# A change to a kernel

A Trainium2 kernel in raw Bass. Each change is traced through the code before it is run; then its result is given, and at the end why.

## The inputs

From the reference program:

~~~python
D_MODEL = 1024
BATCH = 1
SEQ = 512
DEPTH = 2
DEC_BATCH = 1
DEC_SEQ = 512
PAST_LEN = 128
GRID_W = 64
EPS = 1e-6
MLA_HEADS = 8
QK_NOPE = 64
QK_ROPE = 32
V_DIM = 64
Q_LORA = 256
KV_LORA = 256
ROPE_THETA = 10000.0
ATTN_BLOCK = 128
MLA_WIDTH = MLA_HEADS * V_DIM
NA_HEADS = 8
NA_DIM = 64
NA_WIN_H = 8
NA_WIN_W = 16
NA_WIDTH = NA_HEADS * NA_DIM
MIX0_WIDTH = MLA_WIDTH + NA_WIDTH
IN0_SIZES = (Q_LORA, KV_LORA, QK_ROPE, NA_WIDTH, NA_WIDTH, NA_WIDTH, MIX0_WIDTH)
IN0_WIDTH = sum(IN0_SIZES)
ML_HEADS = 4
ML_INNER = 2 * D_MODEL
ML_DIM = ML_INNER // ML_HEADS
ML_CONV = 5
QKV_BLOCK = 4
QKV_NB = ML_INNER // QKV_BLOCK
ML_CHUNK = 128
N_EVEN = (DEPTH + 1) // 2
N_ODD = DEPTH // 2
kernel_name = 'hybrid_mla_natten_mlstm_encoder'
~~~

The reference program's inputs, by name, type and shape:

~~~text
x_prompt: float32 [1, 512, 1024]
x_sample: float32 [1, 512, 1024]
c_prompt: float32 [1, 1024]
c_sample: float32 [1, 1024]
g_norm: float32 [2, 1024]
w_ada: float32 [2, 1024, 3072]
b_ada: float32 [2, 3072]
g_final: float32 [1024]
w_in0: float32 [1, 1024, 3104]
g_qlat: float32 [1, 256]
g_kvlat: float32 [1, 256]
w_uq: float32 [1, 256, 768]
w_ukv: float32 [1, 256, 1024]
na_rpb: float32 [1, 8, 15, 31]
w_out0: float32 [1, 1024, 1024]
w_in1: float32 [1, 1024, 4096]
conv_w: float32 [1, 5, 2048]
conv_b: float32 [1, 2048]
w_q: float32 [1, 512, 4, 4]
w_k: float32 [1, 512, 4, 4]
w_v: float32 [1, 512, 4, 4]
w_gate: float32 [1, 6144, 16]
b_gate: float32 [1, 16]
g_mh: float32 [1, 2048]
skip: float32 [1, 2048]
w_out1: float32 [1, 2048, 1024]
~~~

## The kernel

This version passes the check below. Parts that the changes do not touch are left out, as marked.

~~~python
from collections import namedtuple
import concourse.bass as bass
from concourse import mybir
F32 = mybir.dt.float32
F32R = mybir.dt.float32r
ALU = mybir.AluOpType
ACT = mybir.ActivationFunctionType
AX = mybir.AxisListType
P = 128
D = 1024
T = 512
G = 2
DC = D // P
TM = T // P
# ... lines 15 to 30 left out
RPB_R, RPB_C = 15, 31
HALF_W = GRID_W // 8
BLK_W = GRID_W // TM
VA = dict(c=(0, 16), gn=(16, 32), bada=(32, 80), gfin=(80, 88), gq=(88, 90), gkv=(90, 92), convb=(92, 108))
# ... lines 35 to 44 left out
B_LAT, B_NAQK, B_NAV, B_KR = 0, 4, 12, 16
B_GATE, B_OUT0 = 17, 25
N_ZEARLY = 3
# ... lines 48 to 51 left out
PER_GROUP = dict(
# ... lines 53 to 56 left out
    g_s=16, g_skx=16, g_t=16, g_tr=16, g_u=16, g_v=16, g_vf=16, g_vh=16, g_xh=16, g_xs=16, h_hi=16, h_lo=16, h_scaled=16,
    kr_done=1, lat_add=2, lat_ln=2, lat_ms=2, lat_ready=4, lat_rstd=2, lat_sq=4, ln_done=1, ms_full=2, naqk_hi=8, naqk_lo=8, nav_full=4, nav_out=4,
# ... lines 59 to 62 left out
Group = namedtuple("Group", "a_sync a_gpsimd a_tensor a_scalar a_vector e_sync e_gpsimd e_tensor e_scalar e_vector act_split dve_split stream_weights"
                           " dve_h act_h n_square n_gpsimd n_tensor n_rstd fin_tensor fin_rstd fin_scale fin_out")
# ... lines 65 to 71 stand in the diff
    x_kept = nc.dram_tensor("x_kept", (P, DC * T), F32, kind="Internal").ap()
    t2_masked = nc.dram_tensor("t2_masked", (HEADS, P, T), F32, kind="Internal").ap()
    sems = {}
    def sem(name):
        if name not in sems:
            sems[name] = nc.alloc_semaphore(name)
        return sems[name]
# ... lines 79 to 81 left out
    def take(n, at=None):
        lo = free[0] if at is None else at
        if at is None:
            free[0] += (n + 7) // 8 * 8
        assert lo + n <= 53200, (lo, n)
        return nc.alloc_sbuf_tensor_at(f"at_{lo}_{n}", [P, n], F32, offset=arena_at + 4 * lo)[:, :]
    def chunks(ap, w):
        return ap.rearrange("p (c w) -> p c w", w=w)
    def take_r(name, n, at=None):
        lo = free[0] if at is None else at
# ... lines 92 to 99 left out
    ident = cst("ident")
    vecA, vecB = take(P), take(P)
    mod = take(2 * 24 * G).rearrange("p (l c g) -> p l c g", l=2, g=G)
    scl = take(2 * DC * G).rearrange("p (l c g) -> p l c g", l=2, g=G)
    siluc = take(DC * G)
# ... lines 105 to 110 left out
    xT_lo = free[0]
    xT = chunks(take(DC * T), T)
    htmp_lo = free[0]
    htmp = chunks(take(2 * T), T)
    rstd_lo = free[0]
# ... lines 116 to 120 left out
    acc_lo = free[0]
    acc = take(T)
    LAYER = free[0]
# ... lines 124 to 127 left out
    ada_w = [take(4 * T, at=LAYER + n * T) for n in (12, 16, 20, 24, 36, 40, 44, 48)]
# ... lines 129 to 139 left out
    K0, V0 = Q0 + 8 * T, Q0 + 16 * T
# ... lines 141 to 156 left out
    PT = [take(2 * T, at=at) for at in (V0 + 4 * T, V0 + 6 * T, N0 + 16 * T, N0 + 18 * T)]
    sg_new = chunks(take(2 * T, at=V0), T)
    sg0 = chunks(take(2 * T, at=htmp_lo), T)
    otmp = [take(T, at=rstd_lo), take(T, at=acc_lo)]
# ... lines 161 to 166 left out
    vmla = by_token(V0)
    T2raw = chunks(take(T, at=N0 + 16 * T), T // 2)
    T2new = chunks(take(2 * T, at=N0 + 17 * T), T)
    qcat = chunks(take(8 * T, at=Q0), T)
    kcat = chunks(take(8 * T, at=K0), T)
# ... lines 172 to 180 stand in the diff
    x_next = chunks(take(DC * T, at=V0 + T), T)
    y_rstd = take(T, at=V0)
    lnl = chunks(take(2 * T, at=V0 + 4 * T), T)
    lrs = chunks(take(2 * T, at=V0 + 6 * T), T)
    free[0] = V0 + 8 * T
# ... lines 186 to 213 left out
    g_rows = [take(T, at=L1 + (16 + n) * T) for n in range(4)] + [take(T, at=rstd_lo), take(T, at=htmp_lo)]
    free[0] = acc_lo
# ... lines 216 to 222 left out
    def ps(n):
        return PS[n // 2][:, n % 2 * T:n % 2 * T + T]
    def ps2(n):
        return PS[n][:, :]
    def va(name, n=0):
        return vecA[:, VA[name][0] + n:VA[name][0] + n + 1]
# ... lines 229 to 281 stand in the diff
    F_LATE = FOLDS[-1]
    def p_sync(sp):
        sp.dma_start(rows, rows_in.rearrange("(s p) w -> p s w", p=P)).then_inc(sem("p_rows"), 16)
        sp.dma_start(const[:, 0:CONST_EARLY], const_in[:, 0:CONST_EARLY]).then_inc(sem("p_rows"), 16)
        sp.dma_start(fold_src, fold_in).then_inc(sem("p_raw"), 16)
# ... lines 287 to 295 stand in the diff
        def fold(c):
            if c == 0:
# ... lines 298 to 305 left out
            pe.transpose(b[:, P:2 * P], X[:, 2, c], ident)
# ... lines 307 to 310 left out
        def busy(n):
            for _ in range(n):
                pe.matmul(ps(4), Weff[:, 0:4], Weff[:, 0:16], start=True, stop=True)
        def dense():
            pe.matmul(ps(4), ident, fold_src[:, 0:T], start=True, stop=True)
        pe.wait_ge(sem("p_zero"), 2)
        busy(1)
        pe.wait_ge(sem("p_rows"), 32)
        pe.transpose(ps(0)[:, 0:P], rows[:, 0], ident)
        pe.transpose(ps(0)[:, P:2 * P], rows[:, 1], ident).then_inc(sem("p_vecT"), 1)
        busy(2)
# ... lines 322 to 329 stand in the diff
                fold(c)
                if c in DENSE_AFTER:
# ... lines 332 to 338 stand in the diff
        act.wait_ge(sem("p_vec"), 1)
        act.activation(siluc.rearrange("p (k g) -> p g k", g=G), vecA[:, 0:16].rearrange("p (g k) -> p g k", g=G), ACT.Silu)\
            .then_inc(sem("p_silu"), 1)
# ... lines 342 to 347 left out
        for c in range(DC):
            groups[0].act_h(act, 0, 0, h_A, which=(c,))
            if 2 <= c < 2 + IC - F_LATE:
# ... lines 351 to 353 left out
                act.activation(Gt[:, n], b[:, 0:P], ACT.Copy).then_inc(sem("p_kept"), 1)
                act.activation(BDv[:, n], b[:, P:2 * P], ACT.Copy).then_inc(sem("p_kept"), 1)
# ... lines 356 to 362 stand in the diff
        dve.tensor_copy(vecB, ps(0)[:, P:2 * P]).then_inc(sem("p_vec"), 1)
        blk = cst("blk").unsqueeze(2).to_broadcast([P, 32, 4])
        def expand(c):
            for w in range(3):
                a = Araw[:, w, c, :].unsqueeze(1).to_broadcast([P, 32, 4])
                dve.tensor_tensor(X[:, w, c, :].rearrange("p (n i) -> p n i", i=4), a, blk, ALU.mult).then_inc(sem("p_X"), 1)
# ... lines 369 to 377 left out
        dve.wait_ge(sem("p_zero"), 2)
        for c in range(6):
            expand(c)
        for c in range(F_LATE):
# ... lines 382 to 389 stand in the diff
    def by_col(ap):
# ... lines 391 to 415 left out
    def group(g):
        def at(name, n):
            return PER_GROUP[name] * g + n
        def wait_split(pe, b):
            pe.wait_ge(sem("w_lo"), at("w_lo", b + 1))
        def act_split(act, b):
# ... lines 422 to 428 left out
            act.activation(whi[:, n % PAIRS, :, cols], wring[:, n % SLOTS, :, cols], ACT.Copy).then_inc(sem("w_hi"), 1)
# ... lines 430 to 442 left out
        def stream_weights(sp, consumed_to):
            while streamed[0] < min(B_END * g + consumed_to + PAIRS + SLOTS, B_END * G):
# ... lines 445 to 447 left out
                sp.dma_start(wring[:, n % SLOTS], blocks_in[n % B_END].rearrange("p (k n) -> p k n", k=DC)).then_inc(sem(f"w_in{n % SLOTS}"), 16)
# ... lines 449 to 453 left out
        def pool_squares(pool, n, sqb):
            for c in range(DC if n == 2 and g < G - 1 else DC - 1):
# ... lines 456 to 458 left out
                else:
                    pool.wait_ge(sem("sq_added"), at("sq_added", (DC - 1) * (n - 1) + c))
                    pool.tensor_tensor(acc, acc, sqb[:, c % 2], ALU.add).then_inc(sem("sq_added"), 1)
# ... lines 462 to 466 left out
        def dve_h(dve, n, l, h, src, splits={}, which=range(DC + 1)):
            for c in which:
                if c in splits:
                    dve_split(dve, splits[c])
                if c < DC:
                    if c >= 2:
                        dve.wait_ge(sem("h_lo"), at("h_lo", DC * n + c - 1))
                    dve.scalar_tensor_tensor(htmp[:, c % 2], src[:, c], scl[:, l, c, g:g + 1], rstd, ALU.mult, ALU.mult)\
                        .then_inc(sem("h_scaled"), 1)
                if c >= 1:
                    k = c - 1
                    dve.wait_ge(sem("h_hi"), at("h_hi", DC * n + k + 1))
                    dve.scalar_tensor_tensor(h[1][:, k], htmp[:, k % 2], mod[:, l, k, g:g + 1], h[0][:, k].bitcast(F32),
                                             ALU.add, ALU.subtract).then_inc(sem("h_lo"), 1)
        def act_h(act, n, l, h, which=range(DC)):
            for c in which:
                act.wait_ge(sem("h_scaled"), at("h_scaled", DC * n + c + 1))
                act.activation(h[0][:, c], htmp[:, c % 2], ACT.Identity, bias=mod[:, l, c, g:g + 1]).then_inc(sem("h_hi"), 1)
        def pe_project_two(pe, b, outs, src, h_use):
            steps = [(e, k) for k in range(DC - 2) for e in range(2)] + [(0, DC - 2), (0, DC - 1), (1, DC - 2), (1, DC - 1)]
            for e, k in steps:
                if k == 0:
                    wait_split(pe, b + e)
                if e == 0:
                    pe.wait_ge(sem("h_lo"), at("h_lo", DC * h_use + k + 1))
# ... lines 492 to 508 left out
        def n_square(act, src, c):
            if c >= 2:
                act.wait_ge(sem("nx_add"), at("nx_add", c - 1))
            act.activation(nsq[:, c % 2], src[:, c], ACT.Square).then_inc(sem("nx_sq"), 1)
        def n_gpsimd(pool):
            for c in range(DC):
# ... lines 515 to 517 left out
                else:
                    pool.wait_ge(sem("nx_add"), at("nx_add", c))
                    pool.tensor_tensor(nacc, nacc, nsq[:, c % 2], ALU.add).then_inc(sem("nx_add"), 1)
# ... lines 521 to 523 left out
        def n_rstd(act, bank):
            act.preload_act_table_set("natural_log_exp_and_others")
            act.wait_ge(sem("nx_ms"), at("nx_ms", 1))
            act.activation(rstd, ps(bank), ACT.Ln, bias=cst("eps"), scale=1.0 / D).then_inc(sem("nx_ln"), 1)
# ... lines 528 to 538 left out
        def fin_rstd(act, bank):
            if g < G - 1:
                act.preload_act_table_set("natural_log_exp_and_others")
            act.wait_ge(sem("ms_full"), at("ms_full", 2))
            act.activation(y_rstd, ps(bank), ACT.Ln, bias=cst("eps"), scale=1.0 / D).then_inc(sem("fin_ms"), 1)
            act.wait_ge(sem("fin_ms"), at("fin_ms", 1))
            act.activation(y_rstd, y_rstd, ACT.Exp, scale=-0.5).then_inc(sem("fin_rs"), 1)
        def fin_scale(dve, j):
            dve.wait_ge(sem("fin_rs"), at("fin_rs", 1))
            dve.wait_ge(sem("x_gfin"), at("x_gfin", j + 1))
            dve.tensor_tensor(xT[:, j], xT[:, j], y_rstd, ALU.mult).then_inc(sem("fin_y"), 1)
        def fin_out(eng, j):
# ... lines 551 to 556 stand in the diff
                sp.dma_start(ukv, up_kv).then_inc(sem("up_in"), 16)
            def bias_tables(h):
                if h < HEADS:
                    if h >= 2:
                        sp.wait_ge(sem("t2_band"), at("t2_band", h - 1))
                    src = bass.AP(tensor=rpb_pad.tensor, offset=h * BLK_W * RPB_R * 2 * BLK_W,
                                  ap=[[2 * BLK_W, ROWS], [RPB_R * 2 * BLK_W, BLK_W], [1, T // 2]])
                    sp.dma_start(T2raw[:, h % 2], src).then_inc(sem(f"t2_raw{h % 2}"), 16)
# ... lines 565 to 567 left out
            for b in range(B_OUT0):
                if b == 1:
                    if g == 0:
                        sp.wait_ge(sem("p_fold"), IC)
                    else:
                        sp.wait_ge(sem("blk_done"), B_END * g + 1)
# ... lines 574 to 581 stand in the diff
                if b >= B_GATE:
                    c = b - B_GATE
# ... lines 584 to 589 left out
            stream_weights(sp, B_OUT0)
        def a_gpsimd(pool):
            def latent_squares():
                for n in range(2):
                    pool.wait_ge(sem("lat_sq"), at("lat_sq", 2 * (n + 1)))
                    pool.tensor_tensor(lsq[:, 2 * n], lsq[:, 2 * n], lsq[:, 2 * n + 1], ALU.add).then_inc(sem("lat_add"), 1)
            if g:
                latent_squares()
                return
            pool.wait_ge(sem("const_in"), 16)
# ... lines 600 to 605 stand in the diff
                pool.wait_ge(sem(f"t2_raw{h % 2}"), at(f"t2_raw{h % 2}", 16 * (h // 2 + 1)))
                if h:
# ... lines 608 to 610 left out
                wrap = t[:, :, HALF_W:HALF_W + BLK_W].unsqueeze(1).to_broadcast(parts)
                for o, v, mask in ((0, near, band), (T // 2, wrap, edge)):
# ... lines 613 to 618 stand in the diff
                    pe.wait_ge(sem("rstd_done"), at("rstd_done", 1))
                pe.wait_ge(sem("a_dve" if c % 2 else "a_act"), at("a_dve" if c % 2 else "a_act", 2 + c // 2 + 1))
                if c >= 2:
                    pe.wait_ge(sem("nav_out"), at("nav_out", c - 1))
                for m in range(TM):
                    last = pe.transpose(ps(7 if c % 2 else 4)[:, m * P:(m + 1) * P],
                                        navT[:, c % 2, m * P:(m + 1) * P], ident)
                last.then_inc(sem("nav_full"), 1)
            def bank_free(b):
                if b < B_NAQK:
                    pe.wait_ge(sem("a_dve" if b % 2 else "a_act"), at("a_dve" if b % 2 else "a_act", b // 2 + 1))
                elif b < B_NAV:
                    pe.wait_ge(sem("naqk_lo"), at("naqk_lo", b - B_NAQK + 1))
                elif b < B_KR:
                    pe.wait_ge(sem("a_dve" if b % 2 else "a_act"), at("a_dve" if b % 2 else "a_act", 2 + (b - B_NAV) // 2 + 1))
                elif b == B_KR:
                    pe.wait_ge(sem("kr_done"), at("kr_done", 1))
                else:
                    pe.wait_ge(sem("sg_done"), at("sg_done", b - B_GATE + 1))
            for b in range(B_OUT0):
# ... lines 639 to 654 left out
                if B_NAV + 2 <= b < B_NAV + 2 + TM:
                    token_major(b - 2 - B_NAV)
                if b == 0 and g:
                    pe.wait_ge(sem("h_lo"), at("h_lo", DC))
                if b == 0 and g == 0:
                    pe_project_two(pe, 0, (ps(0), ps(1)), h_A, 0)
                if b == B_KR:
# ... lines 662 to 676 stand in the diff
                    dve.wait_ge(sem("blk_done"), at("blk_done", b + 1))
                    dve.tensor_copy(lat[:, b], ps(b % 4)).then_inc(sem("a_dve"), 1)
                if b == B_NAV + 3:
                    for n, rs in enumerate((lrs[:, 0], lrs[:, 1])):
                        dve.wait_ge(sem("lat_rstd"), at("lat_rstd", n + 1))
                        for c in range(2):
                            dve.scalar_tensor_tensor(lat[:, 2 * n + c], lat[:, 2 * n + c],
                                                     va("gkv" if n else "gq", c), rs, ALU.mult, ALU.mult)\
                                .then_inc(sem("lat_ready"), 1)
                if B_NAV <= b < B_KR and b % 2:
                    dve.wait_ge(sem("blk_done"), at("blk_done", b + 1))
                    dve.tensor_copy(by_block(navT[:, (b - B_NAV) % 2]), in_blocks(ps(b % 4))).then_inc(sem("a_dve"), 1)
                if B_NAQK <= b < B_NAV:
# ... lines 690 to 692 left out
                    if n < 4:
                        for lo, hi, scores in zip(query_pieces(naq[1][:, n]), query_pieces(naq[0][:, n].bitcast(F32)), source_pieces(ps(b % 4))):
                            last = dve.scalar_tensor_tensor(lo, scores, NA_D ** -0.5, hi, ALU.mult, ALU.subtract)
                        last.then_inc(sem("naqk_lo"), 1)
# ... lines 697 to 703 stand in the diff
                        dve.wait_ge(sem("up_hi"), at("up_hi", 2 * (b - B_GATE - 1) + e + 1))
                        dve.tensor_tensor(up_pieces[n][2], up_pieces[n][0], up_pieces[n][1].bitcast(F32), ALU.subtract)\
# ... lines 706 to 720 stand in the diff
                act.activation(nav[:, :, 2 * c:2 * c + 2], ps(7 if c % 2 else 4).rearrange("p (m h d) -> p m h d", m=TM, h=2),
                               ACT.Copy).then_inc(sem("nav_out"), 1)
            for b in range(B_OUT0):
# ... lines 724 to 729 left out
                if b == B_NAV:
                    act.preload_act_table_set("natural_log_exp_and_others")
                    for n in range(2):
                        act.wait_ge(sem("lat_ms"), at("lat_ms", n + 1))
                        act.activation(lnl[:, n], ps(5 + n), ACT.Ln, bias=cst("eps"), scale=1.0 / LAT)\
                            .then_inc(sem("lat_ln"), 1)
                    for n in range(2):
                        act.wait_ge(sem("lat_ln"), at("lat_ln", n + 1))
                        act.activation(lrs[:, n], lnl[:, n], ACT.Exp, scale=-0.5).then_inc(sem("lat_rstd"), 1)
                if b < B_NAQK and b % 2 == 0:
                    act.wait_ge(sem("blk_done"), at("blk_done", b + 1))
                    act.activation(lat[:, b], ps(b % 4), ACT.Copy).then_inc(sem("a_act"), 1)
                if B_NAQK <= b < B_NAV:
# ... lines 743 to 748 left out
                    else:
                        act.activation(nak[0][:, n - 4], ps(b % 4), ACT.Copy).then_inc(sem("naqk_hi"), 1)
                if B_NAV <= b < B_KR and b % 2 == 0:
                    act.wait_ge(sem("blk_done"), at("blk_done", b + 1))
                    act.activation(by_block(navT[:, (b - B_NAV) % 2]), in_blocks(ps(b % 4)), ACT.Copy).then_inc(sem("a_act"), 1)
                if b == B_KR:
                    act.wait_ge(sem("blk_done"), at("blk_done", b + 1))
                    act.activation(kr[0:2 * ROPE], ps(b % 4)[0:2 * ROPE], ACT.Copy).then_inc(sem("kr_done"), 1)
                if b >= B_GATE:
                    c = b - B_GATE
                    act.wait_ge(sem("blk_done"), at("blk_done", b + 1))
                    if c == 0 and g:
                        act.wait_ge(sem("fin_y"), DC * g)
                    if c >= 2:
# ... lines 763 to 768 stand in the diff
                    if b == B_GATE:
                        act.wait_ge(sem("up_in"), at("up_in", 32))
# ... lines 771 to 778 stand in the diff
        J_KR, J_QPE, J_QN, J_QR, J_KN, J_END = 0, 1, 3, 7, 9, 13
# ... lines 780 to 785 stand in the diff
            for p in range(4):
                act.wait_ge(sem("b_full"), at("b_full", J_QN + p + 1))
                for e in range(2):
                    act.activation(qcat[0:64, 2 * p + e], b_bank(J_QN + p)[64 * e:64 * e + 64], ACT.Copy, scale=QS)\
                        .then_inc(sem("b_act"), 1)
            act.wait_ge(sem("b_rs"), at("b_rs", 1))
            for h in range(4, HEADS):
                lo = 32 * (h % 4)
                act.activation(qcat[64:96, h], t0[lo:lo + 32, 1], ACT.Copy).then_inc(sem("b_qr_act"), 1)
            for p in range(2, 4):
                act.wait_ge(sem("b_full"), at("b_full", J_KN + p + 1))
# ... lines 797 to 803 stand in the diff
                dve.wait_ge(sem("const_in"), 16)
                dve.wait_ge(sem("t2_out"), 16 * HEADS)
# ... lines 806 to 808 left out
            dve.tensor_tensor(t0[0:ROPE, 2], b_bank(J_KR)[ROPE:2 * ROPE], cst("cos")[ROPE:2 * ROPE], ALU.mult).then_inc(sem("b_kt"), 1)
            dve.tensor_tensor(t1[0:ROPE, 2], b_bank(J_KR)[0:ROPE], cst("sin", ROPE), ALU.mult).then_inc(sem("b_t1"), 1)
            dve.wait_ge(sem("b_t1"), at("b_t1", 1))
            dve.wait_ge(sem("b_kt"), at("b_kt", 1))
            dve.tensor_tensor(kcat[64:96, 0], t0[0:32, 2], t1[0:32, 2], ALU.add).then_inc(sem("b_kpe"), 1)
            for k in range(2):
                dve.wait_ge(sem("b_full"), at("b_full", J_QR + k + 1))
                dve.tensor_tensor(t1[:, k], b_bank(J_QR + k), cst("sin"), ALU.mult).then_inc(sem("b_t1"), 1)
                dve.wait_ge(sem("b_t1"), at("b_t1", 2 + k))
                dve.wait_ge(sem("b_t0"), at("b_t0", 1 + k))
                if k:
                    dve.tensor_tensor(t0[:, 1], t0[:, 1], t1[:, 1], ALU.add).then_inc(sem("b_rs"), 1)
                else:
                    for h in range(4):
                        lo = 32 * h
                        dve.tensor_tensor(qcat[64:96, h], t0[lo:lo + 32, 0], t1[lo:lo + 32, 0], ALU.add).then_inc(sem("b_qr"), 1)
# ... lines 825 to 829 left out
        def b_gpsimd(pool):
            for n in range(2):
                pool.wait_ge(sem(f"sg_out{n}"), at(f"sg_out{n}", 16 * (DC // 2)))
            for k in range(2):
                pool.wait_ge(sem("b_act"), at("b_act", k + 1))
                pool.tensor_tensor(t0[:, k], qpe[:, k], cst("cos"), ALU.mult).then_inc(sem("b_t0"), 1)
# ... lines 836 to 839 left out
        def b_tensor(pe):
            pe.wait_ge(sem("up_lo"), at("up_lo", 8))
            if g == 0:
# ... lines 843 to 850 stand in the diff
                    pe.wait_ge(sem("b_act"), at("b_act", 2 + 2 * (n - 4 - J_QN + 1)))
                elif n == 11:
# ... lines 853 to 860 left out
                else:
                    w, lo, c = (uq_r, 512 + (n - J_QPE) * P, 0) if n < J_QN else (uq_r, (n - J_QN) * P, 0) if n < J_QR \
# ... lines 863 to 879 left out
        def c_sync(sp):
# ... lines 881 to 895 left out
            sp.dma_start(xT, xs[g]).then_inc(sem("xT_in"), 16)
# ... lines 897 to 904 left out
        def c_tensor(pe):
# ... lines 906 to 952 left out
            NEAR = ((3, 0), (0, 0)), ((1, 1), (2, 0)), ((0, 1), (1, 0)), ((2, 1), (3, 1))
            def turn(j):
                pe.wait_ge(sem("c_nrm"), at("c_nrm", j + 1))
                for q in range(2):
# ... lines 957 to 961 left out
                    for s in (2 * q, 2 * q + 1):
                        for e in range(2):
                            col = 2 * P * (s % 2) + P * e
# ... lines 965 to 987 left out
            def near_values(j, n):
                for s, v in enumerate((0, 2, 1, 3)):
                    if s == 2:
                        pe.wait_ge(sem("c_pd"), at("c_pd", j + 1))
                    for e in range(2):
                        o = ps(6 + n % 2)[64 * e:64 * e + 64]
                        w = nav[:, v, (2 * n + e) % HEADS]
                        if v % 3:
                            parts = [(by_col(o)[:, :, BLK_W * v - HALF_W:BLK_W * v + 3 * HALF_W].rearrange("p r (i c) -> p i r c", c=BLK_W), 0, 2)]
                        else:
                            parts = [(query_cols(o, NEAR[s][k][0]), k, k + 1) for k in range(2)]
# ... lines 999 to 1025 left out
        def c_vector(dve):
# ... lines 1027 to 1029 left out
            for i in range(HALVES + 7):
# ... lines 1031 to 1037 left out
                if i < HALVES:
# ... lines 1039 to 1043 left out
                    else:
# ... lines 1045 to 1047 left out
                        for m in range(TM):
                            lo, wrap = 2 * P * (m % 2), 2 * P * (m // (TM - 1))
# ... lines 1050 to 1064 left out
        def c_scalar(act):
            for i in range(HALVES + LO + 1):
# ... lines 1067 to 1082 left out
                if i < HALVES:
# ... lines 1084 to 1089 left out
                    for m, n in enumerate(range(stats(i).start, stats(i).stop)):
                        if u < HEADS:
                            last = act.activation(Pt[:, i % 4, m], ps(s_bank(i) + m), ACT.Exp, bias=nmx[:, n:n + 1],
                                                  accum_out=rsum[:, n:n + 1])
# ... lines 1094 to 1107 left out
        MS_BANK, BIAS_BANK, Z_BANK = 7, 2, (0, 1, 3)
# ... lines 1109 to 1171 left out
        E_BANK, GATE_BANK = 4, 7
# ... lines 1173 to 1189 left out
                    pe.wait_ge(sem("h_lo"), at("h_lo", DC + k + 1))
# ... lines 1191 to 1223 left out
        def dve_up(dve):
# ... lines 1225 to 1227 left out
            if g == 0:
                dve.wait_ge(sem("blk_done"), at("blk_done", B_XM))
                parts = ps(BIAS_BANK)[:, 0:2 * N_ZEARLY * G].rearrange("p (e s r) -> p e r s", s=2, r=G)
# ... lines 1231 to 1238 left out
            for c in range(IC):
                if c == 1:
                    early_z(2)
                src, y = up_bank(c), yconv[:, c % 2]
# ... lines 1243 to 1247 left out
                for n, t in enumerate((0, 1, 3, 4)):
                    d = t - 2
                    lo, hi = max(0, -d), T - max(0, d)
# ... lines 1251 to 1519 left out
        def e_scalar(act):
# ... lines 1521 to 1532 left out
            def decay(h, i):
# ... lines 1534 to 1539 left out
                for d in range(2):
# ... lines 1541 to 1544 left out
                    lo, hi = (0, i * P) if d == 0 else ((i + 1) * P, T)
# ... lines 1546 to 1641 left out
        def e_vector(dve):
# ... lines 1643 to 1674 left out
            def gate_columns():
                dve.wait_ge(sem("f_pe"), at("f_pe", 3))
                src = ps(GATE_BANK)[:, 0:64].rearrange("p (m k r) -> p m k r", m=4, k=2)
                dve.tensor_scalar(cols[:, :, 0], src[:, :, 0], -1.0, None, ALU.mult).then_inc(sem("f_colc"), 1)
                dve.tensor_copy(cols[:, :, 1], src[:, :, 1]).then_inc(sem("f_colc"), 1)
# ... lines 1680 to 1689 left out
            def weights(h, i):
# ... lines 1691 to 1694 left out
                for d in range(2):
                    lo, hi = reach(d, i)
                    dve.scalar_tensor_tensor(sl[d][:, lo:hi], ps(i)[:, lo:hi], ML_D ** -0.5, sl[d][:, lo:hi],
                                             ALU.mult, ALU.mult, accum_out=den[:, i, d:d + 1]).then_inc(sem("g_P"), 1)
# ... lines 1699 to 1707 left out
                lo, hi = i * P, (i + 1) * P
# ... lines 1709 to 1712 left out
                dve.scalar_tensor_tensor(Pn[:, i, lo:hi], sl[1][:, lo:hi], r[:, 1:2], Pn[:, i, lo:hi],
                                         ALU.mult, ALU.add).then_inc(sem("g_Pn"), 1)
# ... lines 1715 to 1788 left out
            scaled_u(ML_H - 1)
            lo_u(ML_H - 1, (0, 1))
# ... lines 1791 to 1796 stand in the diff
                    if n == N_AT + 3:
                        dve.wait_ge(sem("rstd_done"), 2 * (g + 1) + 1)
# ... lines 1799 to 1801 left out
                if half:
                    dve.wait_ge(sem("blk_done"), at("blk_done", b + 1))
                    dve.scalar_tensor_tensor(xT[:, j], ps(j), mod[:, 1, 16 + j, g:g + 1], xT[:, j],
                                             ALU.mult, ALU.add).then_inc(sem("x_upd"), 1)
        return Group(a_sync, a_gpsimd, a_tensor, a_scalar, a_vector, e_sync, e_gpsimd, e_tensor, e_scalar, e_vector, act_split, dve_split,
                     stream_weights, dve_h, act_h, n_square, n_gpsimd, n_tensor, n_rstd, fin_tensor, fin_rstd, fin_scale, fin_out)
    groups.extend(group(g) for g in range(G))
    LAST = groups[G - 1]
    with nc.Block() as block:
        @block.sync
        def _(sp):
# ... lines 1813 to 1818 left out
            sp.wait_ge(sem("y_out"), 16 * DC * G)
        @block.gpsimd
        def _(pool):
# ... lines 1822 to 1826 left out
        def _(pe):
# ... lines 1828 to 1833 left out
        def _(act):
# ... lines 1835 to 1840 left out
        def _(dve):
# ... lines 1842 to 1847 left out
def constants():
# ... lines 1849 to 1869 left out
    col, key = np.arange(P)[:, None] % BLK_W, np.arange(2 * BLK_W)[None, :]
# ... lines 1871 to 1894 left out
    for tile, name, key in ((VA, "gn", "g_norm"), (VA, "bada", "b_ada"), (VA, "gfin", "g_final"), (VA, "gq", "g_qlat"),
                            (VA, "gkv", "g_kvlat"), (VA, "convb", "conv_b"), (VB, "convw", "conv_w"), (VB, "gmh", "g_mh"),
                            (VB, "skip", "skip")):
        put((P if tile is VB else 0) + tile[name][0], a[key])
    return rows
def blocks(w_in0, w_out0, w_in1, w_out1):
    import numpy as np
    def cut(w, lo):
        return w[:, lo:lo + P].reshape(DC, P, P).transpose(1, 0, 2).reshape(P, DC * P)
    out = []
    for b in range(B_END):
        if b < B_NAQK:
            out.append(cut(w_in0, b * P))
        elif b < B_KR:
            out.append(cut(w_in0, 544 + (b - B_NAQK) * P))
        elif b == B_KR:
            out.append(cut(w_in0, 512))
        elif b < B_OUT0:
            out.append(cut(w_in0, 2080 + (b - B_GATE) * P))
        elif b < B_ZEARLY:
            out.append(cut(w_out0, (b - B_OUT0) * P))
        elif b < B_XM:
            out.append(cut(w_in1, INNER + (b - B_ZEARLY) * P))
        elif b < B_Z + N_ZEARLY:
            out.append(cut(w_in1, (b - B_XM) * P))
        elif b < B_OUT1:
            out.append(cut(w_in1, INNER + (b - B_Z) * P))
        else:
            j, half = out1_block(b)
            out.append(cut(w_out1[half * D:(half + 1) * D], j * P))
    return np.stack(out)
# ... lines 1926 to 1938 left out
def padded(rpb):
    import numpy as np
    c = np.zeros((HEADS, BLK_W, RPB_R, 2 * BLK_W), np.float32)
    flipped = np.zeros((HEADS, RPB_R, 3 * BLK_W), np.float32)
    flipped[:, :, HALF_W:HALF_W + RPB_C] = rpb.reshape(HEADS, RPB_R, RPB_C)[:, ::-1, ::-1]
# ... lines 1944 to 1946 left out
def kernel(**inputs):
    import numpy as np
    import concourse.bacc as bacc
    from concourse.bass_utils import run_bass_kernel_spmd
    a = {k: np.asarray(v) for k, v in inputs.items()}
# ... lines 1952 to 1958 stand in the diff
    arrays = {k: np.ascontiguousarray(v) for k, v in arrays.items()}
# ... lines 1960 to 1966 stand in the diff
~~~

## The check

Each version is built for the chip and then run in the instruction-level simulator with its race detector on. The run must end, and the outputs must be finite and agree with the reference within bounds. A version can fail by a data race, a semaphore race, a deadlock, NaN or inf, wrong values, a read of memory that it has not written, or a refusal by the build. The simulator fills memory that was never written with NaN and refuses most reads of bytes that still belong to an earlier tile. The race detector takes semaphore waits and drains, with what follows from them, as order. Queue order serves between TensorE's matmuls and transposes, except in the row-tile case below; on another engine it does not order a compute instruction's write after an earlier compute instruction's read, whatever the distance. It also counts as data races, when nothing orders them, two engines on one PSUM bank and 32-partition quadrant, reads included; two matmuls from different row tiles of one tiling mode into one bank and quadrant; and two Pool instructions in which different Q7 cores both read or both write the same 16 partitions, the cores being counted from each operand's start partition. A wait on an engine's compute instruction covers its earlier compute instructions. Most reads of SBUF or PSUM bytes last written under another tensor's name are refused, padding included.

## Change 1, to the kernel above

~~~diff
--- before.py
+++ after.py
@@ -65,7 +65,7 @@
 def out1_block(b):
     quad, n = divmod(b - B_OUT1, 8)
     return 4 * quad + n % 4, n // 4
-def trunk(nc, xs, rows_in, fold_in, w_ada, blocks_in, up_q, up_kv, rpb_pad, const_in, out):
+def trunk(nc, xs, rows_in, c_in, fold_in, w_ada, w_late, blocks_in, up_q, up_kv, rpb_pad, const_in, out):
     a_rows = nc.dram_tensor("a_rows", (2 * ML_H, T), F32, kind="Internal").ap()
     z_kept = nc.dram_tensor("z_kept", (IC, P, T), F32, kind="Internal").ap()
     sg_kept = nc.dram_tensor("sg_kept", (DC, P, T), F32, kind="Internal").ap()
@@ -172,9 +172,13 @@
     t0 = chunks(take(3 * T, at=V0), T)
     t1 = chunks(take(3 * T, at=N0 + 16 * T), T)
     qpe = chunks(take(2 * T, at=htmp_lo), T)
-    navT = chunks(take(2 * T, at=htmp_lo), T)
+    nav_turned = [chunks(take(2 * T, at=at), T) for at in (xT_lo + 6 * T, htmp_lo)]
     lsq = chunks(take(4 * T, at=N0 + 20 * T), T)
-    ada_q = [take(2 * T, at=V0 + n * T) for n in (2, 9)]
+    late_w = [take(D, at=V0 + 2 * T), take(D, at=xT_lo)]
+    late_g = take(D, at=xT_lo + 2 * T)
+    late_p = take(D, at=xT_lo + 4 * T)
+    srep = [take(D, at=V0 + 9 * T), take(D, at=htmp_lo)]
+    unread = take(2 * (acc_lo - rstd_lo), at=rstd_lo).rearrange("p (h w) -> p h w", h=2)[:, :, 0:T]
     ada_rows = take(T, at=acc_lo)
     nsq = chunks(take(2 * T, at=N0 + 22 * T), T)
     nacc = take(T, at=V0)
@@ -229,53 +233,90 @@
     def vb(name, n=0):
         return vecB[:, VB[name][0] + n:VB[name][0] + n + 1]
     streamed = [0]
-    ADA_STEPS = 2 * DC
-    ADA_AT = {b: s for s, b in enumerate((1, 3, 4, 6, 7, 9, 10, 12, 14, 15, 17, 18, 20, 21, 22, 23))}
-    ADA_BANK = (7, 7, 5)
-    TURN_BANK = (5, 6, 6)
-    MOD_SET = 7
+    ADA_BANK, TURN_BANK = 7, 5
+    LATE = 3 * DC
+    LATE_AT = [b for b in range(1, 25) for _ in range(0 if b == 16 else 2 if b == 14 else 1)]
+    ONE_SLOT = 16
+    MOD_SET = 9
     N_AT = 4
     groups = []
-    def ada_part(p, k, q, n):
-        col = 2 * DC * p + 4 * q
-        l, c = divmod(col, 3 * DC)
-        return w_ada[l, k * P:(k + 1) * P, c * P:(c + 4 * n) * P]
-    def ada_load(sp, s):
-        if s >= 1:
-            sp.wait_ge(sem("ada_used"), DC + s)
-        for r in range(2):
-            sp.dma_start(ada_q[r], ada_part(1 + s // DC, s % DC, 2 * r, 2)).then_inc(sem(f"ada_in{r}"), 16)
-    def ada_step(pe, p, k, parts):
+    def late_slot(t):
+        return t % 2 if t < ONE_SLOT else 0
+    def late_uses(t):
+        return [u for u in range(t + 1) if late_slot(u) == late_slot(t)]
+    def late_load(sp, t):
+        uses = late_uses(t)
+        if len(uses) > 1:
+            sp.wait_ge(sem("late_col"), G * (uses[-2] + 1))
+        sp.dma_start(late_w[late_slot(t)], w_late[t]).then_inc(sem(f"ada_in{late_slot(t)}"), 16)
+    def late_column(dve, t, g):
+        if g == 0:
+            dve.wait_ge(sem(f"ada_in{late_slot(t)}"), 16 * (1 + len(late_uses(t))))
+        if t == 0:
+            dve.wait_ge(sem("p_silu"), g + 2)
+        if t or g:
+            dve.wait_ge(sem("late_col"), G * t + g)
+        l, c = divmod(2 * DC + t, 3 * DC)
+        w = late_w[late_slot(t)].rearrange("p (h w) -> p h w", h=2)
+        dve.scalar_tensor_tensor(w if g else unread, w, 1.0, srep[g].rearrange("p (h w) -> p h w", h=2), ALU.mult, ALU.mult,
+                                 accum_out=mod[:, l, c, g:g + 1]).then_inc(sem("late_col"), 1)
+    def late_bias(eng, l, c):
+        lo = VA["bada"][0] + 3 * DC * l + c
+        o = mod[:, l, c:c + DC, :]
+        return eng.tensor_tensor(o, o, vecA[:, lo:lo + DC].unsqueeze(2).to_broadcast([P, DC, G]), ALU.add).then_inc(sem("mod_set"), 1)
+    def late_section(dve, t):
+        l, c = divmod(2 * DC + t + 1 - DC, 3 * DC)
+        dve.wait_ge(sem("late_col"), G * (t + 1))
+        late_bias(dve, l, c)
+        if t + 1 == LATE:
+            dve.wait_ge(sem("mod_set"), MOD_SET - G)
+            scale_columns(dve, l)
+    def scale_columns(dve, l):
+        at_gn = VA["gn"][0] + DC * l
+        for g in range(G):
+            dve.scalar_tensor_tensor(scl[:, l, :, g], mod[:, l, DC:2 * DC, g], 1.0, vecA[:, at_gn:at_gn + DC], ALU.add, ALU.mult)\
+                .then_inc(sem("mod_set"), 1)
+    def gate_load(sp, k):
+        if k:
+            sp.wait_ge(sem("late_sum"), G * k)
+        sp.dma_start(late_g, w_late[LATE + k]).then_inc(sem("ada_in2"), 16)
+    def gate_products(pool, k):
+        if k == 0:
+            pool.wait_ge(sem("p_silu"), 1 + G)
+        pool.wait_ge(sem("ada_in2"), 16 * (k + 2))
+        if k:
+            pool.wait_ge(sem("late_sum"), G * k)
+        for g in range(G):
+            if g:
+                pool.wait_ge(sem("late_prod"), G * k + g)
+            pool.tensor_tensor(late_g if g else late_p, late_g, srep[g], ALU.mult).then_inc(sem("late_prod"), 1)
+    def gate_sums(act, k):
+        for g in range(G):
+            act.wait_ge(sem("late_prod"), G * k + g + 1)
+            o = late_g if g else late_p
+            act.activation(o, o, ACT.Copy, accum_out=mod[:, 1, 2 * DC + k, g:g + 1]).then_inc(sem("late_sum"), 1)
+    def ada_step(pe, k):
         for q in range(4):
-            if p:
-                pe.wait_ge(sem(f"ada_in{q // 2}"), 16 * (DC * (p - 1) + k + 1))
-            last = pe.matmul(ps(ADA_BANK[p])[32 * q:32 * q + G], siluc[:, G * k:G * k + G], parts[q],
+            last = pe.matmul(ps(ADA_BANK)[32 * q:32 * q + G], siluc[:, G * k:G * k + G], ada_w[k][:, q * T:(q + 1) * T],
                              start=(k == 0), stop=(k == DC - 1))
         last.then_inc(sem("ada_used"), 1)
-    def ada_turn(pe, p):
-        pe.wait_ge(sem("ada_ev"), p + 1)
+    def ada_turn(pe):
+        pe.wait_ge(sem("ada_ev"), 1)
         for n in range(4):
-            last = pe.transpose(ps(TURN_BANK[p])[:, n * P:(n + 1) * P], ada_rows[:, n * P:(n + 1) * P], ident)
+            last = pe.transpose(ps(TURN_BANK)[:, n * P:(n + 1) * P], ada_rows[:, n * P:(n + 1) * P], ident)
         last.then_inc(sem("ada_T"), 1)
-    def ada_evict(dve, p):
-        dve.wait_ge(sem("ada_used"), DC * (p + 1))
-        if p:
-            dve.wait_ge(sem("ada_T"), p)
-        dve.tensor_copy(ada_rows, ps(ADA_BANK[p])).then_inc(sem("ada_ev"), 1)
-    def ada_add(dve, p):
-        dve.wait_ge(sem("ada_T"), p + 1)
-        lo = VA["bada"][0] + 2 * DC * p
-        o = mod.rearrange("p l c g -> p (l c) g")[:, 2 * DC * p:2 * DC * (p + 1)].rearrange("p (q n) g -> p q n g", q=4)
-        src = ps(TURN_BANK[p]).rearrange("p (n q r) -> p q n r", n=4, q=4)[:, :, :, 0:G]
+    def ada_evict(dve):
+        dve.wait_ge(sem("ada_used"), DC)
+        dve.tensor_copy(ada_rows, ps(ADA_BANK)).then_inc(sem("ada_ev"), 1)
+    def ada_add(dve):
+        dve.wait_ge(sem("ada_T"), 1)
+        lo = VA["bada"][0]
+        o = mod[:, 0, 0:2 * DC, :].rearrange("p (q n) g -> p q n g", q=4)
+        src = ps(TURN_BANK).rearrange("p (n q r) -> p q n r", n=4, q=4)[:, :, :, 0:G]
         bias = vecA[:, lo:lo + 2 * DC].rearrange("p (q n) -> p q n", q=4).unsqueeze(3).to_broadcast([P, 4, 4, G])
         dve.tensor_tensor(o, src, bias, ALU.add).then_inc(sem("mod_set"), 1)
-        if p != 1:
-            l = p // 2
-            dve.wait_ge(sem("mod_set"), 5 if l else 1)
-            at_gn = VA["gn"][0] + DC * l
-            for g in range(G):
-                dve.scalar_tensor_tensor(scl[:, l, :, g], mod[:, l, DC:2 * DC, g], 1.0, vecA[:, at_gn:at_gn + DC], ALU.add, ALU.mult)\
-                    .then_inc(sem("mod_set"), 1)
+        dve.wait_ge(sem("mod_set"), 1)
+        scale_columns(dve, 0)
     FOLD_BANKS = (2, 3, 2, 3, 2, 3, 2, 3, 2, 3, 2, 3, 2, 3, 4, 6)
     FOLDS = (5, 6, 7, 8, 9, 10, 12, 12)
     DENSE_AFTER = (1, 3)
@@ -287,9 +328,11 @@
         for k in range(DC):
             if k == 1:
                 sp.dma_start(xT, xs[0]).then_inc(sem("xT_in"), 16)
-            sp.dma_start(ada_w[k], ada_part(0, k, 0, 4)).then_inc(sem(f"p_w{k}"), 16)
+            sp.dma_start(ada_w[k], w_ada[k * P:(k + 1) * P, :]).then_inc(sem(f"ada_in{k}"), 16)
         groups[0].stream_weights(sp, -SLOTS)
-        ada_load(sp, 0)
+        sp.wait_ge(sem("ada_used"), 4)
+        late_load(sp, 0)
+        sp.dma_start(srep[0], c_in[0:1, :].to_broadcast([P, D])).then_inc(sem("ada_in3"), 16)
         sp.dma_start(const[:, CONST_EARLY:CONST_W], const_in[:, CONST_EARLY:CONST_W]).then_inc(sem("const_in"), 16)
         groups[0].stream_weights(sp, -PAIRS)
     def p_tensor(pe):
@@ -322,8 +365,8 @@
         pe.wait_ge(sem("p_silu"), 1)
         folded = 0
         for k in range(DC):
-            pe.wait_ge(sem(f"p_w{k}"), 16)
-            ada_step(pe, 0, k, [ada_w[k][:, q * T:(q + 1) * T] for q in range(4)])
+            pe.wait_ge(sem(f"ada_in{k}"), 16)
+            ada_step(pe, k)
             if k == 5:
                 groups[0].n_tensor(pe, 6)
             for c in range(folded, FOLDS[k]):
@@ -332,7 +375,7 @@
                     dense()
             folded = FOLDS[k]
         fold(F_LATE)
-        ada_turn(pe, 0)
+        ada_turn(pe)
         for c in range(F_LATE + 1, IC):
             fold(c)
     def p_scalar(act):
@@ -356,7 +399,7 @@
                 act.activation(Weff[:, 2 * n:2 * n + 2, 0:16], b[:, 2 * P:2 * P + 32].rearrange("p (a n) -> p a n", a=2), ACT.Copy)\
                     .then_inc(sem("p_kept"), 1)
     def p_vector(dve):
-        dve.memset(ps(ADA_BANK[0]), 0.0).then_inc(sem("p_zero"), 1)
+        dve.memset(ps(ADA_BANK), 0.0).then_inc(sem("p_zero"), 1)
         dve.memset(Weff.rearrange("p c x -> p (c x)"), 0.0).then_inc(sem("p_zero"), 1)
         dve.wait_ge(sem("p_vecT"), 1)
         dve.tensor_copy(vecA, ps(0)[:, 0:P]).then_inc(sem("p_vec"), 1)
@@ -382,8 +425,8 @@
             keep(c)
             if c + 6 < IC:
                 expand(c + 6)
-        ada_evict(dve, 0)
-        ada_add(dve, 0)
+        ada_evict(dve)
+        ada_add(dve)
         dve.wait_ge(sem("mod_set"), 3)
         dve.wait_ge(sem("rstd_done"), 1)
         groups[0].dve_h(dve, 0, 0, h_A, xT, splits={1: 0, 2: 1})
@@ -551,6 +594,7 @@
             eng.wait_ge(sem("fin_y"), at("fin_y", j + 1))
             eng.dma_start(out[g, j * P:(j + 1) * P, :], xT[:, j]).then_inc(sem("y_out"), 16)
         FIN_BANK = 6
+        navT = nav_turned[g]
         def a_sync(sp):
             def latent_weights():
                 sp.dma_start(uq, up_q).then_inc(sem("up_in"), 16)
@@ -574,8 +618,15 @@
                     latent_weights()
                 if g == 0 and 5 <= b < 5 + 2 * (HEADS + 1) and b % 2:
                     bias_tables((b - 5) // 2)
-                if g == 0 and b in ADA_AT and ADA_AT[b] + 1 < ADA_STEPS:
-                    ada_load(sp, ADA_AT[b] + 1)
+                if g == 0:
+                    for t in range(1, LATE):
+                        if max(LATE_AT[t] - 1, 1) == b:
+                            if t == 1:
+                                sp.wait_ge(sem("h_lo"), DC)
+                                sp.dma_start(srep[1], c_in[1:2, :].to_broadcast([P, D])).then_inc(sem("ada_in4"), 16)
+                            late_load(sp, t)
+                    if b % 2 and b // 2 < DC:
+                        gate_load(sp, b // 2)
                 stream_weights(sp, b + 1)
                 if g and 5 <= b < 5 + DC:
                     groups[g - 1].fin_out(sp, b - 5)
@@ -600,6 +651,8 @@
             parts = [P, 2, ROWS, BLK_W]
             band = cst("band").rearrange("p (b c) -> p b c", b=2).unsqueeze(2).to_broadcast(parts)
             edge = cst("edge").unsqueeze(2).unsqueeze(3).to_broadcast(parts)
+            for k in range(2):
+                gate_products(pool, k)
             for h in range(HEADS):
                 if h == 1:
                     latent_squares()
@@ -613,6 +666,10 @@
                     new = T2new[:, h % 2, o:o + T // 2].rearrange("p (b k c) -> p b k c", b=2, c=BLK_W)
                     last = pool.tensor_tensor(new, v, mask, ALU.add)
                 last.then_inc(sem("t2_band"), 1)
+                if h + 2 < DC:
+                    gate_products(pool, h + 2)
+            pool.wait_ge(sem("late_sum"), G * DC)
+            late_bias(pool, 1, 2 * DC)
         def a_tensor(pe):
             def token_major(c):
                 if c == 0:
@@ -662,15 +719,6 @@
                     pe_project_narrow(pe, b, ps(b % 4), h_A)
                 elif b >= 2 or g:
                     pe_project(pe, b, ps(b % 4), h_A)
-                if g == 0:
-                    if b in ADA_AT:
-                        ada_step(pe, 1 + ADA_AT[b] // DC, ADA_AT[b] % DC,
-                                 [ada_q[q // 2][:, q % 2 * T:(q % 2 + 1) * T] for q in range(4)])
-                    if b == B_NAV + 1:
-                        pe.wait_ge(sem("lat_ln"), at("lat_ln", 2))
-                        ada_turn(pe, 1)
-                    if b == B_OUT0 - 1:
-                        ada_turn(pe, 2)
         def a_vector(dve):
             for b in range(B_OUT0):
                 if b < B_NAQK and b % 2:
@@ -697,7 +745,16 @@
                     else:
                         dve.tensor_tensor(nak[1][:, n - 4], ps(b % 4), nak[0][:, n - 4].bitcast(F32), ALU.subtract)\
                             .then_inc(sem("naqk_lo"), 1)
+                todo = [t for t in range(LATE) if LATE_AT[t] == b] if g == 0 else []
+                for t in todo[:1]:
+                    late_column(dve, t, 0)
                 dve_split(dve, b + PAIRS)
+                for t in todo:
+                    if t > todo[0]:
+                        late_column(dve, t, 0)
+                    late_column(dve, t, 1)
+                    if (t + 1) % DC == 0:
+                        late_section(dve, t)
                 if B_GATE + 1 <= b < B_GATE + 5:
                     for e in range(2):
                         n = b - B_GATE - 1 + 4 * e
@@ -706,15 +763,6 @@
                             .then_inc(sem("up_lo"), 1)
                 if g and 4 <= b < 4 + DC:
                     groups[g - 1].fin_scale(dve, b - 4)
-                if g == 0:
-                    if b == 12:
-                        ada_evict(dve, 1)
-                    if b == 13:
-                        ada_add(dve, 1)
-                    if b == B_OUT0 - 2:
-                        ada_evict(dve, 2)
-                    if b == B_OUT0 - 1:
-                        ada_add(dve, 2)
         def a_scalar(act):
             def nav_evict(c):
                 act.wait_ge(sem("nav_full"), at("nav_full", c + 1))
@@ -763,6 +811,12 @@
                         act.wait_ge(sem(f"sg_out{c % 2}"), at(f"sg_out{c % 2}", 16 * (c // 2)))
                     act.activation(sg_new[:, c % 2], ps(b % 4), ACT.Silu).then_inc(sem("sg_done"), 1)
                 act_split(act, b + PAIRS)
+                if g == 0 and b == 0:
+                    for n in range(G):
+                        act.wait_ge(sem(f"ada_in{3 + n}"), 32)
+                        act.activation(srep[n], srep[n], ACT.Silu).then_inc(sem("p_silu"), 1)
+                if g == 0 and b >= 3 and b % 2 and (b - 3) // 2 < DC:
+                    gate_sums(act, (b - 3) // 2)
                 if B_NAV + 2 <= b < B_NAV + 2 + TM:
                     nav_evict(b - B_NAV - 2)
                 if B_GATE <= b < B_GATE + 4:
@@ -771,8 +825,10 @@
                         if g:
                             act.wait_ge(sem("y_out"), 16 * DC * g)
                         else:
-                            act.wait_ge(sem("h_scaled"), DC)
+                            act.wait_ge(sem("late_col"), G * ONE_SLOT)
                         act.wait_ge(sem("lat_ready"), at("lat_ready", 4))
+                    if g == 0 and b == B_GATE + 1:
+                        act.wait_ge(sem("late_sum"), G * DC)
                     for n in (b - B_GATE, b - B_GATE + 4):
                         act.activation(up_pieces[n][1], up_pieces[n][0], ACT.Copy).then_inc(sem("up_hi"), 1)
         QS = QK ** -0.5
@@ -780,6 +836,8 @@
         def b_bank(n):
             return ps((n + 4) % 8 if n < 8 else n - 8)
         def b_scalar(act):
+            if g == 0:
+                act.wait_ge(sem("mod_set"), MOD_SET)
             for n in range(2):
                 act.wait_ge(sem("b_full"), at("b_full", J_QPE + n + 1))
                 act.activation(qpe[:, n], b_bank(J_QPE + n), ACT.Copy, scale=QS).then_inc(sem("b_act"), 1)
@@ -797,7 +855,6 @@
                 for e in range(2):
                     act.activation(kcat[0:64, 2 * p + e], b_bank(J_KN + p)[64 * e:64 * e + 64], ACT.Copy).then_inc(sem("b_kn_act"), 1)
             if g == 0:
-                act.wait_ge(sem("mod_set"), MOD_SET)
                 act.activation(shl[:, :, 0:G], mod[:, 1, 0:DC, :], ACT.Copy).then_inc(sem("shl"), 1)
         def b_vector(dve):
             if g == 0:
@@ -843,8 +900,6 @@
                 pe.wait_ge(sem("const_in"), 16)
             for n in range(J_END):
                 o = b_bank(n)
-                if g == 0 and n == TURN_BANK[2] - 4:
-                    pe.wait_ge(sem("mod_set"), 5)
                 if n == 4:
                     pe.wait_ge(sem("sg_done"), at("sg_done", DC))
                 if 8 <= n < 11:
@@ -1791,6 +1846,8 @@
             dve_split(dve, B_TAIL + 1 + PAIRS)
             lo_u(ML_H - 1, (2, 3))
             dve.wait_ge(sem("x_back"), at("x_back", 16))
+            if g == 0:
+                dve.wait_ge(sem("mod_set"), MOD_SET)
             for b in range(B_TAIL + 2, B_END):
                 n = b - B_TAIL
                 if g + 1 < G and N_AT + 3 <= n < N_AT + 4 + DC:
@@ -1952,7 +2009,10 @@
     arrays = {
         "xs": np.stack([a[k][0].T.reshape(DC, P, T).transpose(1, 0, 2) for k in ("x_prompt", "x_sample")]),
         "rows_in": vectors(a), "fold_in": folded(a),
-        "w_ada": a["w_ada"], "blocks_in": blocks(a["w_in0"][0], a["w_out0"][0], a["w_in1"][0], a["w_out1"][0]),
+        "c_in": np.concatenate([a["c_prompt"].reshape(1, D), a["c_sample"].reshape(1, D)]),
+        "w_ada": a["w_ada"][0][:, 0:2 * D],
+        "w_late": np.concatenate([a["w_ada"][0][:, 2 * D:3 * D], a["w_ada"][1]], axis=1).T.reshape(4 * DC, P, D),
+        "blocks_in": blocks(a["w_in0"][0], a["w_out0"][0], a["w_in1"][0], a["w_out1"][0]),
         "up_q": by_part(a["w_uq"][0], ((0, NOPE), (NOPE, QK))), "up_kv": by_part(a["w_ukv"][0], ((0, NOPE), (NOPE, NOPE + VD))),
         "rpb_pad": padded(a["na_rpb"]), "const_in": constants(),
     }
@@ -1960,7 +2020,7 @@
     nc = bacc.Bacc("TRN2", target_bir_lowering=False, num_devices=1)
     t = {k: nc.dram_tensor(k, v.shape, F32, kind="ExternalInput").ap() for k, v in arrays.items()}
     out = nc.dram_tensor("out", (G, D, T), F32, kind="ExternalOutput").ap()
-    trunk(nc, t["xs"], t["rows_in"], t["fold_in"], t["w_ada"], t["blocks_in"], t["up_q"], t["up_kv"], t["rpb_pad"], t["const_in"], out)
+    trunk(nc, t["xs"], t["rows_in"], t["c_in"], t["fold_in"], t["w_ada"], t["w_late"], t["blocks_in"], t["up_q"], t["up_kv"], t["rpb_pad"], t["const_in"], out)
     r = run_bass_kernel_spmd(nc, [arrays], core_ids=[0])
     y = np.ascontiguousarray(np.swapaxes(np.asarray(r.results[0]["out"]), 1, 2))
     return y[0:1], y[1:2]
~~~

### Trace

**Step 1. Inventory, in diff order.**
- `trunk` gains `c_in` and `w_late`.
- `navT` becomes `nav_turned` (xT_lo+6T for g=0, htmp_lo for g=1). `ada_q` goes. New are `late_w` (V0+2T, xT_lo), `late_g` (xT_lo+2T), `late_p` (xT_lo+4T), `srep` (V0+9T, htmp_lo) and `unread` (T words at rstd_lo and T at acc_lo).
- The ADA helpers are replaced. Layer 0 columns 0..15 stay on TensorE (banks 7, 5). 24 columns go to VectorE and 8 gate columns to Pool then ScalarE. `MOD_SET` becomes 9.
- p_sync: `p_w{k}` becomes `ada_in{k}`, plus a wait `ada_used >= 4`, a late load and `srep[0]`.
- p_tensor and p_vector: renames.
- a_sync, a_gpsimd, a_vector, a_scalar: new calls. a_tensor loses its ADA steps and turns.
- b_scalar waits `MOD_SET` first. b_tensor loses a wait of 5. e_vector gains a wait.
- Host: `c_in`, sliced `w_ada`, transposed `w_late`.

**Step 2. Indices.** LATE_AT is 1..13 for t=0..12, 14 for t=13 and 14, 15 for t=15, and 17..24 for t=16..23: 24 entries. Column t goes to divmod(16+t, 24): t=0 gives (0,16), t=8 gives (1,0), t=23 gives (1,15). Gate k goes to (1,16+k). On the host, rows 128t..128t+127 of the transpose are those output columns, and `LATE + k` = 24..31 is w_ada[1] column chunk 16+k. The bias offset 32+24l+c matches the old flat order. Values agree.

**Step 3. Can the shared `ada_in` counters be met by the wrong DMA?** ada_in0 and ada_in3 get second increments only after `sp.wait_ge(sem("ada_used"), 4)`, when TensorE has passed its waits on k=0..3. ada_in1, ada_in2 and ada_in4 get theirs after `h_lo >= DC`, which follows mod_set, hence all eight steps. Slot 0 is expected at 16*(1+uses): t=0 is 32, t=2 is 48, t=16 has nine uses, 160. Each reload waits `late_col >= G*(uses[-2]+1)`, so one DMA is in flight per semaphore. No mix-up.

**Step 4. First writes over xT, htmp, rstd and acc.** `srep[1]`, `late_w[1]` and `late_g` are loaded after h_lo 8. That covers VectorE's earlier reads of xT and htmp, and act_h through the h_hi waits. `unread` is written by VectorE over rstd after `p_silu >= 2`. ScalarE raises that after its own waits for h_scaled 8, so the rstd reads are done. The acc half was read by the transposes, and ada_add waited `ada_T`. VectorE's navT at b=13 rides on the same p_silu wait.

**Step 5. Column trips.** t=0: g=0 reads late_w[0] into `unread`; g=1 waits late_col 1 and p_silu 3, then overwrites late_w[0] in place. t=1 waits 2, then 3. At b=14, t=13 g=0, the split, t=13 g=1, then t=14 both. t=23 waits 46 and 47. Each RAW and WAR on the queue has its completion wait. Both inputs start on partition 0, and accum_out is a [P,1] column.

**Step 6. Gate trips.** Load k waits late_sum 2k; Pool waits ada_in2 16(k+2) and late_sum 2k. k=0: late_p, then late_g in place after late_prod 1. ScalarE sums each after late_prod 2k+g+1. k=7: load at b=15, products after h=5, sums at b=17. All operands are SBUF, which Pool can reach.

**Step 7. mod_set.** ada_add gives 1 and the scales 3. Sections at t=7, 15, 23 give 4, 5, 6 without Pool; Pool's late_bias adds one. The wait `MOD_SET - G` = 7 therefore needs all of them. Two scales make 9. Pool's increment lies behind late_sum and p_silu, so the waits for 1 and 3 cannot take it.

**Step 8. Does anything block in a circle?** In p_sync, `ada_used 4` needs only loads already issued. At b=1 sync waits h_lo, which the prologue supplies. ScalarE b=0 splits before waiting ada_in4, so sync's b=0 stream can proceed. At sync b=13, load 14 waits late_col 26, from VectorE b=13, whose weights were issued at sync b=12. At sync b=17, load 17 waits 34 from VectorE b=17, likewise supplied. gate_load(1) at b=3 waits ScalarE b=3, supplied by sync b=2. VectorE b=24 waits Pool, whose last table comes from sync b=19. One piece is hidden: latent_squares now sits behind gate_sums(1) at ScalarE b=5, and the TensorE block waiting lat_add is left out. Its printed consumer, lat_ms, is at b=12, so room appears ample.

**Step 9. Late overwrites.** qpe covers srep[1], but b_scalar waits mod_set 9, behind every column and product. t0 covers late_w[0]: Pool comes after b_act, and VectorE waited late_col 48 in its own section. qcat work on ScalarE follows the same wait. xT, rstd and acc get fresh contents before later use; the deciding xT reload waits are hidden.

**Step 10. The up pieces over xT.** The old `h_scaled` wait and the group 1 y_out wait imply that some of the hi pieces lie in xT. Pieces 0 and 4 go at b=17, after late_col 32 ends slot 1. nav_evict(3), earlier in that trip, waited nav_full 4, so navT is free. Do pieces 0 and 4 touch late_g or late_p, whose sums were just issued with no late_sum wait until b=18? The piece addresses are left out. The `ONE_SLOT` and b=18 waits fit a layout where the first two pieces stay inside slot 1. This stays open, not a finding.

**Step 11. Banks.** The old passes in banks 7, 5 and 6 are gone, so the removed wait of 5 for bank 6 has no reader left to guard. Bank 7's evict and bank 5's add precede h_lo, which every block waits for.

**Step 12. Weighing.** Nothing printed fails. The riskiest access is the up piece write over `late_w[1]`, closed by `act.wait_ge(sem("late_col"), G * ONE_SLOT)`. The remaining doubt is a data race there with the gate sums, then a block around lat_add. The forecast is a pass.

Verdict before the run: it passes the check (chance of passing: 70 in 100).

### Result

The version passed the check. It also gave the right result on a Trainium2 chip.

## Why change 1 passed

A near version failed with a semaphore race:

~~~text
SemaphoreRace: SP (I-192) increments semaphore 100:p_rows from 32 to 48 and is not ordered after PE (I-1876)'s wait for it >= 32, which can be met by SP (I-177) (incremented it to 16), SP (I-178) (incremented it to 32) and also by SP (I-178) (incremented it to 32) and this update: on hardware the wait may pass after either.
~~~

From that version to this one:

~~~diff
--- before.py
+++ after.py
@@ -331,6 +331,7 @@
             sp.dma_start(ada_w[k], w_ada[k * P:(k + 1) * P, :]).then_inc(sem(f"ada_in{k}"), 16)
         groups[0].stream_weights(sp, -SLOTS)
+        sp.wait_ge(sem("ada_used"), 4)
         late_load(sp, 0)
-        sp.dma_start(srep[0], c_in[0:1, :].to_broadcast([P, D])).then_inc(sem("p_rows"), 16)
+        sp.dma_start(srep[0], c_in[0:1, :].to_broadcast([P, D])).then_inc(sem("ada_in3"), 16)
         sp.dma_start(const[:, CONST_EARLY:CONST_W], const_in[:, CONST_EARLY:CONST_W]).then_inc(sem("const_in"), 16)
         groups[0].stream_weights(sp, -PAIRS)
@@ -623,5 +624,5 @@
                             if t == 1:
                                 sp.wait_ge(sem("h_lo"), DC)
-                                sp.dma_start(srep[1], c_in[1:2, :].to_broadcast([P, D])).then_inc(sem("p_rows"), 16)
+                                sp.dma_start(srep[1], c_in[1:2, :].to_broadcast([P, D])).then_inc(sem("ada_in4"), 16)
                             late_load(sp, t)
                     if b % 2 and b // 2 < DC:
@@ -813,5 +814,5 @@
                 if g == 0 and b == 0:
                     for n in range(G):
-                        act.wait_ge(sem("p_rows"), 32 + 16 * (n + 1))
+                        act.wait_ge(sem(f"ada_in{3 + n}"), 32)
                         act.activation(srep[n], srep[n], ACT.Silu).then_inc(sem("p_silu"), 1)
                 if g == 0 and b >= 3 and b % 2 and (b - 3) // 2 < DC:
@@ -825,6 +826,8 @@
                             act.wait_ge(sem("y_out"), 16 * DC * g)
                         else:
-                            act.wait_ge(sem("h_scaled"), DC)
+                            act.wait_ge(sem("late_col"), G * ONE_SLOT)
                         act.wait_ge(sem("lat_ready"), at("lat_ready", 4))
+                    if g == 0 and b == B_GATE + 1:
+                        act.wait_ge(sem("late_sum"), G * DC)
                     for n in (b - B_GATE, b - B_GATE + 4):
                         act.activation(up_pieces[n][1], up_pieces[n][0], ACT.Copy).then_inc(sem("up_hi"), 1)
~~~

The easiest break is a completion count used twice. In the near version `srep[0]` incremented `sem("p_rows")`, on which TensorE waits for 32 before `pe.transpose(ps(0)[:, 0:P], rows[:, 0], ident)`. SP queued that load with no wait on TensorE. The message names it: I-192's step from 32 to 48 is not ordered after I-1876's wait for 32, so I-178 plus I-192 could supply the 32 while I-177 (likely the `rows` load) is outstanding.

This version counts `srep[0]` on `ada_in3`, whose earlier wait for 16 belongs to ADA step k=3. `sp.wait_ge(sem("ada_used"), 4)` precedes the load; the fourth increment is step 3's last matmul, issued after that wait passed. The same line orders `late_load(sp, 0)` on `ada_in0`, which the near version would also have left unordered; its message does not show that. `srep[1]` on `ada_in4` follows `sp.wait_ge(sem("h_lo"), DC)`, behind all eight steps. ScalarE's wait for 32 on each then needs both loads.

The deciding rule is the message's: a wait must not be satisfiable by a later, unordered increment. The Trainium skill's DMA page gives the hardware reason: two DMAs in flight on one semaphore can fill a count before the first has landed.

The trace in hindsight. The forecast was right. Step 3 decided it: it found the second increments on `ada_in0` and `ada_in3` behind `ada_used` 4 and those on `ada_in1`, `ada_in2` and `ada_in4` behind `h_lo`, which is what the near version's message turns on.

Recounted: 24 entries in `LATE_AT`, 48 for t=2, 160 for t=16, waits of 26 and 34 for loads 14 and 17, and `mod_set` 7 then 9.

Step 8's room around `lat_add`, step 9's xT reload and step 10's piece addresses rested on left-out lines. The run reported no deadlock and no race there; the addresses stay unprinted. Step 12 ranked that piece write as riskiest, while the near version fell at the counts of step 3.

To carry over. When a change gives an existing DMA semaphore another load, find every earlier wait on it and check that the issuing queue waits for something that follows that wait, or that follows the increments that the wait counts; the higher threshold at the new consumer does not protect the old one.
